# A change to a kernel

A Trainium2 kernel in raw Bass. Each change is traced through the code before it is run; then its result is given, and at the end why.

## The inputs

From the reference program:

~~~python
D_MODEL = 1024
BATCH = 1
SEQ = 256
DEPTH = 2
MLA_HEADS = 8
MLA_NOPE = 64
MLA_ROPE = 32
MLA_QK = MLA_NOPE + MLA_ROPE
MLA_V = 64
MLA_Q_RANK = 384
MLA_KV_RANK = 256
ROPE_BASE = 10000.0
Q_BLOCK = 128
GLA_HEADS = 4
GLA_DK = 64
GLA_DV = 128
GLA_GATE_RANK = 16
GLA_TAU = 16.0
GLA_CHUNK = 64
S5_CH = 512
S5_GROUP = 16
S5_GROUPS = S5_CH // S5_GROUP
S5_STATE = 64
S5_DT_MIN = 0.001
S5_DT_MAX = 0.1
N_BRANCH = 3
BRANCH_W = 512
D_FF = 4 * D_MODEL
EPS = 1e-6
IN_SIZES = (MLA_Q_RANK, MLA_KV_RANK, MLA_ROPE,
            GLA_HEADS * GLA_DK, GLA_HEADS * GLA_DK, GLA_HEADS * GLA_DV, GLA_GATE_RANK, GLA_HEADS * GLA_DV,
            S5_CH,
            N_BRANCH * D_MODEL)
D_IN = sum(IN_SIZES)
DEPTH_2 = 1
HEAD_DIM = 64
HEADS_PER_GROUP = 8
DILATED_GROUPS = ((128, 1), (512, 4), (2048, 16))
N_GROUPS = len(DILATED_GROUPS)
N_ATTN_HEADS = N_GROUPS * HEADS_PER_GROUP
ATTN_W = N_ATTN_HEADS * HEAD_DIM
ATTN_OUT_W = HEADS_PER_GROUP * HEAD_DIM
BLOCK = 128
RMS_EPS = 1e-6
def setup_inputs(seed=0):
    out = dict(first_inputs(seed))
    for name, value in second_inputs(seed + 1).items():
        if name != "x":
            out[name + "_2"] = value
    return out
def setup_inputs(seed=0):
    import zlib
    import numpy as np
    out = dict(_drawn_inputs(seed))
    spreads = {}
    factors = {'mla_q_norm_g': 8.0,
     'mla_kv_norm_g': 8.0,
     'mla_q_head_g': 8.0,
     'mla_k_head_g': 8.0,
     'gla_b_gate': 2.752,
     'gla_out_g': 5.876,
     's5_lam_re': 64.0,
     's5_b_re': 3.423,
     's5_b_im': 3.375,
     's5_c_re': 3.444,
     's5_c_im': 3.448,
     's5_b_glu': 48.772,
     'gate_b': 8.0,
     'rel_bias_table_2': 8.005,
     'b_glu_2': 18.075,
     'b_dw_2': 9.731,
     'b_conv_ln_2': 18.719,
     'b_conv_out_2': 12.407,
     'g_post_ffn_2': 8.524,
     'g_pre_mix_2': 6.216,
     'g_conv_ln_2': 6.663,
     'g_post_mix_2': 7.252}
    for name, (base, spread) in spreads.items():
        noise = np.random.default_rng([zlib.crc32(name.encode()), seed]).standard_normal(out[name].shape)
        drawn = base * np.exp(spread * noise) if base else spread * noise
        out[name] = __import__('jax').numpy.asarray(drawn.astype(out[name].dtype))
    for name, factor in factors.items():
        out[name] = (out[name] * factor).astype(out[name].dtype)
    return out
~~~

## The kernel

This version passes the check below. Parts that the changes do not touch are left out, as marked.

~~~python
import numpy as np
P = 128
T = 256
NT = T // P
DM = 1024
KD = DM // P
DEPTH = 2
HEADS, NOPE, ROPE, VD = 8, 64, 32, 64
QK = NOPE + ROPE
QR, KVR = 384, 256
GH, GDK, GDV, GRANK, CHUNK = 4, 64, 128, 16, 64
S5C, S5G, S5I, S5N = 512, 32, 16, 64
SJ = S5G * S5N // P
# ... lines 14 to 30 left out
SLAB = 1024
RING = 3
ROWS = {}
# ... lines 34 to 39 left out
        ROWS[name] = (at, n)
        at += n
    return at
N_ROWS = _rows()
# ... lines 44 to 106 left out
SPLIT = ("w_in_z", "w_out", "w_ff1", "w_ff2")
# ... lines 108 to 113 left out
def build(nc, A, consts_dram, oneh_dram, where, out_dram, scratch):
# ... lines 115 to 121 left out
    A = dict(A, w_in_z=A["w_in"])
    SLABS = first_slabs()
    NS = len(SLABS)
    SPN = split_counts(SLABS, SPLIT)
    def is_split(slab):
        return slab[0] in SPLIT
    def is_split2(slab):
        return slab[0] in SPLIT2
    I_Z, I_GV, I_UQ, I_UKV, I_GATE = 0, 19, 23, 27, 29
    I_BRB, I_GLU, I_BRA, I_BRC, I_OUT, I_FF = 53, 57, 59, 63, 67, 75
# ... lines 132 to 142 left out
    with ctx:
        def sb(name, shape, dt=f32, c=ctx):
            return c.enter_context(nc.sbuf_tensor(name, shape, dt))
        def sem(name):
            return ctx.enter_context(nc.semaphore(name))
        def sig(name, per, base=0):
            return Signal(sem(name), per, base)
        xt = sb("xt", [P, NT, DM])
# ... lines 151 to 156 left out
        w_hi = [sb(f"w_hi{i}", [P, SLAB], f32r) for i in range(RING)]
        w_lo = [sb(f"w_lo{i}", [P, SLAB], f32r) for i in range(RING)]
        sq = sb("sq", [P, KD, T])
        cst = sb("cst", [P, consts_dram.shape[1]])
# ... lines 161 to 166 stand in the diff
        cols = sb("cols", [P, P])
        def C(name, p0=0, p1=P):
            at, n = where[name]
            return cst[p0:p1, at:at + n]
# ... lines 171 to 184 left out
        nb = sb("nb", [P, 8], c=first)
# ... lines 186 to 215 left out
        ps = ctx.enter_context(nc.psum_tensor("ps", [P, 8 * 512], f32))
        def bank(i):
            return ps[:, 512 * i:512 * i + 512]
        P_DT, P_LR, P_TH, P_TA, P_R, P_FRE, P_FIM, P_X0, P_X1, P_X2, P_N, P_F, P_A, P_SQ = range(14)
# ... lines 220 to 222 left out
        def SP(i):
            return bank(2)[:, SJ * i:SJ * i + SJ]
# ... lines 225 to 228 left out
        PG = [bank(i) for i in range(PG_BANKS)]
        PO = bank(2)
        PY = bank(3)
        PA = [bank(4 + i) for i in range(4)]
        PAall = ps[:, 2048:4096]
        NP = KD // 2
        def piece(x, p):
            return x[:, 2 * p:2 * p + 2, :]
        def tok(x, i):
            return x[:, i // 2, 512 * (i % 2):512 * (i % 2) + 512]
# ... lines 239 to 242 left out
        def ps_piece(p):
            return PAall[:, 2 * T * p:2 * T * p + 2 * T].rearrange("p (a t) -> p a t", t=T)
        def ps_half(k, b):
            at = 2048 * (k - 1) + DM * b
# ... lines 247 to 253 stand in the diff
        evac = sig("evac", NU, 1)
        act_step = sig("act_step", STEPS_ACT)
        dve_step = sig("dve_step", STEPS_DVE)
        consts_in = sig("consts_in", 0)
        x_in = [sig(f"x_in{b}", 0) for b in range(NT)]
        vec_in = sig("vec_in", 16 * (len(ROWS) + 2))
        mat_in = sig("mat_in", 16 * 6)
        vec_T = sig("vec_T", 1)
        cols_ok = sig("cols_ok", 1)
# ... lines 263 to 269 stand in the diff
        ml_ok = sig("ml_ok", NP)
# ... lines 271 to 330 left out
        x_end = sig("x_end", NP, NP)
        stored = sig("stored", 0)
        def up_at(c):
            return I_FF if c == 0 else I_FF + 4 * c - 2
        def down_at(c):
            return I_FF + 4 * c + (4 if c < NCH - 1 else 2)
# ... lines 337 to 345 stand in the diff
        L = DEPTH
        J_GLU, J_Q, J_K, J_V, J_GATE, J_CO, J_AO, J_MO, J_FF = 0, 16, 28, 40, 52, 68, 76, 80, 88
# ... lines 348 to 409 left out
        def col2(name, i=0):
            at = ROWS2[name][0] + i
# ... lines 412 to 418 stand in the diff
            return J_FF + 6 * c + (8 if c < NC2 - 1 else 4)
# ... lines 420 to 424 left out
        def norm_rows(act, A_, l, k, b, ready):
# ... lines 426 to 428 left out
            A_(tok(sqt, 2 * b), tok(xt, 2 * b), ACT.Square, accum_out=c[0]).then_inc(norm_sq.s, 1)
            act.wait_ge(norm_sq.s, norm_sq(l, n + 1))
            A_(c[1], c[0], ACT.Identity, scale=1.0 / DM, bias=C("eps")).then_inc(norm_ln.s, 1)
            act.wait_ge(*ready(2 * b + 1))
            A_(tok(sqt, 2 * b + 1), tok(xt, 2 * b + 1), ACT.Square, accum_out=c[2]).then_inc(norm_sq.s, 1)
            act.wait_ge(norm_sq.s, norm_sq(l, n + 2))
            act.wait_ge(norm_ln.s, norm_ln(l, n + 1))
# ... lines 436 to 446 stand in the diff
                    dve.wait_ge(ht_ps.s, ht_ps(l, j // 2 + 1))
                ins = V.tensor_scalar(hN[:, j, :], ps_h(j), gain_col(gain, j), None, ALU.mult)
                if j % 2:
                    ins.then_inc(hf_ok.s, 1)
        def norm_lo(dve, stt, l, gain_col, gain, at=0):
            for j in range(KD):
                if j % 2 == 0:
                    dve.wait_ge(hh_ok.s, hh_ok(l, at + j // 2 + 1))
                ins = stt(h_lo[:, j, :], ps_h(j), gain_col(gain, j), h_hi[:, j, :],
                          ALU.mult, ALU.subtract)
# ... lines 457 to 467 stand in the diff
            act.wait_ge(hf_ok.s, hf_ok(l, at + p + 1))
            A_(piece(h_hi, p), ps_piece(p), ACT.Copy).then_inc(mh_ok.s, 1)
        def merged(dve, tt, stt, l, first_slab, g, other, at, factor):
            for p in range(NP + 1):
                if p < NP:
                    dve.wait_ge(used.s, used(l, first_slab + p + 1))
# ... lines 474 to 476 left out
                if p:
                    dve.wait_ge(mh_ok.s, mh_ok(l, p))
                    tt(piece(h_lo, p - 1), ps_piece(p - 1), piece(h_hi, p - 1), ALU.subtract).then_inc(ml_ok.s, 1)
        def down(MM, l, w, f, k, first_k, last_k, blocks=(0, 1)):
            by_rows(MM, l, w, f_hi[f], f_lo[f], k, first_k, last_k, ps_tok, blocks)
        def by_rows(MM, l, w, f_h, f_l, k, first_k, last_k, out, blocks=(0, 1)):
# ... lines 483 to 494 stand in the diff
            for k in range(KD - RING):
# ... lines 496 to 503 left out
        def second_vectors(sp):
            for name, (at, n) in ROWS2.items():
                src = A[name + "_2"][0:1].rearrange("o (j p) -> (o j) p", p=P)
                sp.dma_start(rows[at:at + n, :], src).then_inc(vec2_in.s, 16)
# ... lines 508 to 519 left out
        def second_band(sp, part):
            n = 6
            band = bass.AP(scratch.tensor, 384 * n * part, [[1, P], [384, n], [1, 2 * P]])
            sp.dma_start(BB[:, n * part:n * part + n, :], band).then_inc(bb_in.s, 16)
        def sp_second(sp):
# ... lines 525 to 536 stand in the diff
                        spread = bass.AP(A[name].tensor, 0, [[0, P], [1, DM]])
                        sp.dma_start(gp[:, r, :], spread).then_inc(gp_in.s, 16)
                if i == 2:
                    sp.wait_ge(x_end.s, x_end(L, 0))
            for b in range(NT):
                sp.wait_ge(post_ok.s, 4 + 2 * b + 2)
                sp.dma_start(out_dram[0, P * b:P * b + P, :], xt[:, b, :]).then_inc(stored.s, 16)
            sp.wait_ge(stored.s, 16 * NT)
        def pool_second(pool):
            for i in range(N2):
                _, _, kt, _, n = SL2[i]
# ... lines 548 to 556 stand in the diff
            step = [0]
            def link(ins):
                step[0] += 1
                ins.then_inc(step2_a.s, 1)
                act.wait_ge(step2_a.s, step[0])
            def prep(upto):
                while ready[0] < min(upto, N2):
                    i = ready[0]
                    ready[0] += 1
# ... lines 566 to 574 stand in the diff
                for n, (o, i, f, kw) in enumerate(writes):
                    ins = A_(o, i, f, **kw)
                    if n == len(writes) - 1:
                        ins.then_inc(evac.s, 1)
            def rms(src, n, dst, eps="eps"):
                act.preload_act_table_set("natural_log_exp_and_others")
                link(A_(dst, src, ACT.Ln, scale=1.0 / n, bias=C(eps)))
                return A_(dst, dst, ACT.Exp, scale=-0.5)
            def pre_norm(k):
# ... lines 584 to 591 stand in the diff
                    if j % 2:
                        ins.then_inc(hh_ok.s, 1)
            def post_norm(k, slab):
                act.preload_act_table_set("natural_log_exp_and_others")
                for b in range(NT):
                    if b == 0:
                        act.wait_ge(tm_out.s, tm_out(L, 3 * k - 1))
                    else:
                        act.wait_ge(used.s, used(L, slab + 1))
                    c = slice(16 + b, 17 + b)
                    link(A_(sqt[:, b, :], ps_half(k, b), ACT.Square, accum_out=nt[:, c]))
                    link(A_(nt[:, c], nt[:, c], ACT.Ln, scale=1.0 / DM, bias=C("eps4" if k == 1 else "eps")))
# ... lines 604 to 613 stand in the diff
                    act.wait_ge(glu_ok.s, j - 1)
                evacuate(V_GLU + j, J_GLU + 2 * j + 1, [
                    (fr[:, j % 2, 0, :], b[:, 0, :], ACT.Identity, dict(bias=col2("b_glu", j))),
                    (fr[:, j % 2, 1, :], b[:, 1, :], ACT.Tanh, dict(scale=0.5, bias=nb2[:, j:j + 1]))])
            for r, (V0, J0, dst) in enumerate(((V_Q, J_Q, q2), (V_K, J_K, k2))):
                for u in range(6):
                    src = PG[(V0 + u) % 3].rearrange("p (n c) -> p n c", c=P)
# ... lines 621 to 629 left out
            A_(rs[:, T:2 * T], PY[:, 0:T], ACT.Copy, scale=1.0 / DM).then_inc(mu_ok.s, 1)
# ... lines 631 to 638 left out
            def take_pair(pr):
                act.wait_ge(pv2_ps.s, pr + 1)
                A_(o2[:, pr, :].rearrange("p (n c) -> p n c", c=P), o2_ps(pr), ACT.Copy).then_inc(o2_ok.s, 1)
            exps(0)
            act.wait_ge(ln_ps.s, 1)
            rms(PY[:, 0:T], DM, rs[:, 0:T], "eps_ln").then_inc(ln_rs.s, 1)
            for n in range(16):
# ... lines 646 to 649 left out
                A_(PT2[n % 2][:, 0:w], ps[:, PT_AT:PT_AT + w], ACT.Copy).then_inc(pt2_ok.s, 1)
# ... lines 651 to 656 left out
                if n in (2, 3):
                    for j in range(4 * (n - 2), 4 * (n - 2) + 4):
                        A_(sq[:, j, :], CA[:, j, :], ACT.Tanh, scale=0.5, bias=nb2[:, 8 + j:9 + j]).then_inc(lnt_ok.s, 1)
# ... lines 660 to 672 left out
            for p in range(NP):
                merged_hi(act, A_, L, NP, p)
                prep(J_MO + p + 1)
# ... lines 676 to 682 stand in the diff
                u = V_FF + 2 * c
                th, gt, up_ = ffb[c % 2]
                evacuate(u, up2_at(c) + 1, [(gt, pair(u % 3), ACT.Copy, {}),
# ... lines 686 to 689 left out
        def dve_second(dve):
            V = nc.vector
            step = [0]
            def link(ins):
                step[0] += 1
                ins.then_inc(step2_d.s, 1)
                dve.wait_ge(step2_d.s, step[0])
# ... lines 697 to 700 left out
            def post_norm(k):
                for i in range(4):
# ... lines 703 to 706 left out
                    stt(y, y, nt[:, 16 + b:17 + b], gp[:, k - 1, 512 * (i % 2):512 * (i % 2) + 512],
                        ALU.mult, ALU.mult).then_inc(post_pr.s, 1)
# ... lines 709 to 716 stand in the diff
                dve.wait_ge(evac.s, evac(L, V_GLU + j + 1))
                stt(Up[:, j, CONVW - 1:], fr[:, j % 2, 1, :], 1.0, fr[:, j % 2, 0, :], ALU.add, ALU.mult)\
# ... lines 719 to 781 left out
            dve.wait_ge(evac.s, evac(L, V_CO + 4))
            stt(gc, gc, 1.0, hN[:, :, :], ALU.add, ALU.mult).then_inc(co_ok.s, 1)
            dve.wait_ge(co_ok.s, 1)
# ... lines 785 to 792 stand in the diff
                dve.wait_ge(evac.s, evac(L, V_FF + 2 * c + 2))
                if c >= 2:
                    dve.wait_ge(used.s, used(L, down2_at(c - 2) + 2))
# ... lines 796 to 798 left out
                stt(f_lo[c % 2][:, :, :], gt, 0.5, f_hi[c % 2][:, :, :], ALU.mult, ALU.subtract).then_inc(ff2_ok.s, 1)
            post_norm(2)
        def pe_second(pe):
            MM = nc.tensor.matmul
            ones = C("ones")
            def split_mm(out, w, x, first_k, last_k, skip=False):
                MM(out, w[0], x[0], start=first_k, stop=False, skip_group_check=skip)
                MM(out, w[0], x[1], start=False, stop=False, skip_group_check=skip)
# ... lines 807 to 813 stand in the diff
            def product32(i, out, c0, x, fresh=None):
                w, _ = weights(i)
                kt = SL2[i][2]
                for k in range(kt):
                    if fresh is not None and k % 2 == 0:
                        pe.wait_ge(hf_ok.s, hf_ok(L, NP * fresh + k // 2 + 1))
                    last = MM(out, w[:, k, c0:c0 + P], x[:, k, :], start=k == 0, stop=k == kt - 1)
                return last
            def free(u):
                pe.wait_ge(evac.s, evac(L, max(u - PG_BANKS + 1, 0)))
            def product(i, out, c0, x_hi, x_lo, fresh=None):
                wh, wl = weights(i)
                kt = SL2[i][2]
                for k in range(kt):
                    if fresh is not None and k % 2 == 0:
                        pe.wait_ge(hl_ok.s, hl_ok(L, NP * fresh + k // 2 + 1))
# ... lines 830 to 832 left out
            def token_major(out, w, half):
                for b in range(NT):
                    tb = slice(P * b, P * b + P)
                    for k in range(4):
                        x, first_k = 4 * half + k, half == 0 and k == 0 and b == 0
# ... lines 838 to 846 left out
            def tiles(J0, V0, lo, hi):
                for t in range(lo, hi):
# ... lines 849 to 856 left out
                    last.then_inc(used.s, 1)
# ... lines 858 to 925 left out
            def up(c):
                for s in range(2):
                    u = V_FF + 2 * c + s
                    free(u)
                    for m in range(2):
                        product(up2_at(c) + 2 * s + m, pair(u % 3)[:, m, :], 0, h_hi, h_lo,
                                fresh=None if c or s or m else 1).then_inc(used.s, 1)
# ... lines 933 to 947 left out
        def _(sp):
            sp.wait_ge(rows_zero.s, 1)
            sp.dma_start(cst[:, :], consts_dram).then_inc(consts_in.s, 16)
            for b in range(NT):
                sp.dma_start(xt[:, b, :], A["x"][0, P * b:P * b + P, :]).then_inc(x_in[b].s, 16)
            for l in range(DEPTH):
                one = slice(l, l + 1)
                def vectors(v):
                    one = slice(v, v + 1)
                    for name, (at, n) in ROWS.items():
                        src = A[name][one]
                        if name.startswith("s5_lam"):
                            src = src.rearrange("o (j g) n -> (o j) (g n)", g=2)
                        elif name == "s5_d":
                            src = src.rearrange("o (q g) i -> (o q) (g i)", q=4)
                        elif "head_g" in name:
                            pass
                        else:
                            src = src.rearrange("o (j p) -> (o j) p", p=P)
                        sp.dma_start(rows[at:at + n, 0:src.shape[1]], src).then_inc(vec_in.s, 16)
# ... lines 968 to 970 left out
                def load(i):
                    w, r0, kt, c0, n = SLABS[i]
                    src = A[w][one, r0:r0 + kt * P, c0:c0 + n].rearrange("o (k p) n -> (o p) k n", p=P)
# ... lines 974 to 981 stand in the diff
                        for r, name in enumerate(("s5_b_re", "s5_b_im")):
                            for g in range(2):
                                mat = A[name][one].rearrange("o (j g) n i -> (o g) n j i", g=2)[g]
                                sp.dma_start(Bn[64 * g:64 * g + 64, r, :, :], mat).then_inc(mat_in.s, 16)
# ... lines 986 to 992 stand in the diff
                        vectors(0)
                    if i == I_FF + 6:
# ... lines 995 to 1012 left out
        def _(pool):
            for l in range(DEPTH):
                for i in range(NS):
                    _, _, kt, _, n = SLABS[i]
# ... lines 1017 to 1025 stand in the diff
        def _(act):
            step = [0]
            def link(ins, l):
                step[0] += 1
                ins.then_inc(act_step.s, 1)
                act.wait_ge(act_step.s, act_step(l, step[0]))
# ... lines 1032 to 1034 left out
            for l in range(DEPTH):
                step[0] = 0
                ready = [0]
                def prep(upto):
                    while ready[0] < min(upto, NS):
                        i = ready[0]
                        ready[0] += 1
# ... lines 1042 to 1050 stand in the diff
                    act.wait_ge(used.s, used(l, last + 1))
                    for n, (o, i, f, kw) in enumerate(writes):
# ... lines 1053 to 1060 stand in the diff
                        if j % 2:
# ... lines 1062 to 1074 stand in the diff
                        wr = [(Z[:, Z_KPE - 1, :], PG[u % PGF][:, 0:T], ACT.Copy, {}),
                              (Z[0:QK, Z_KPE, :], PG[u % PGF][0:QK, T:2 * T], ACT.Copy, {})]
# ... lines 1077 to 1102 left out
                    if u == 7:
# ... lines 1104 to 1106 left out
                        A_(PA[0], PA[0], ACT.Exp, scale=-0.5).then_inc(lat_rs.s, 1)
# ... lines 1108 to 1110 left out
                for r, dst in enumerate((BT, CT)):
                    act.wait_ge(bc_ps.s, bc_ps(l, r + 1))
                    src = ps[:, 2048:3072]
                    A_(dst[:, :, :, :].rearrange("p r q n -> p (r q n)"), src, ACT.Copy).then_inc(bc_T.s, 1)
# ... lines 1115 to 1194 left out
                def take_pair(pr):
                    act.wait_ge(pv_ps.s, pv_ps(l, pr + 1))
                    A_(o[:, pr, :], PO[:, 0:T], ACT.Copy).then_inc(o_pair.s, 1)
                exps(0)
                for n in range(8):
# ... lines 1200 to 1207 left out
                    A_(PTs[n % 2][:, 0:w], PA[3][:, 0:w], ACT.Copy).then_inc(pt_ok.s, 1)
                    if n == 0:
                        act.wait_ge(evac.s, evac(l, gate_use(5) + 1))
                        A_(G[:, KD:KD + 4, :], G[:, KD:KD + 4, :], ACT.Tanh, scale=0.5).then_inc(gates_t.s, 1)
# ... lines 1212 to 1223 left out
                for p in range(NP):
                    merged_hi(act, A_, l, NP, p)
                    prep(I_OUT + p + 1)
# ... lines 1227 to 1234 stand in the diff
                    evacuate(U_FF + c, up_at(c) + 1,
                             [(fr[:, c % 2, :, :], pair((U_FF + c) % PGF), ACT.Relu, {})])
                prep(NS)
# ... lines 1238 to 1240 left out
        def _(dve):
# ... lines 1242 to 1244 left out
            def link(ins):
                step[0] += 1
                ins.then_inc(dve_step.s, 1)
                dve.wait_ge(dve_step.s, dve_step(lay[0], step[0]))
# ... lines 1249 to 1258 left out
            for l in range(DEPTH):
                step[0] = 0
                lay[0] = l
# ... lines 1262 to 1281 stand in the diff
                lim = cols[:, ROWS["s5_lam_im"][0]:ROWS["s5_lam_im"][0] + SJ]
                link(V.tensor_scalar(SS(S_LRE), cols[:, a:a + SJ], -1e-4, None, ALU.min))
                mul(SP(P_LR), SS(S_LRE), SP(P_DT))
# ... lines 1285 to 1436 left out
                for n in (1, 2):
                    src = d1 if n == 1 else d0[:, 1, :, :]
# ... lines 1439 to 1470 left out
                def maxima(n):
# ... lines 1472 to 1475 left out
                    diag = s2[:, :, w - P:w]
# ... lines 1477 to 1511 left out
                for p in range(NP):
                    dve.wait_ge(used.s, used(l, I_BRB + p + 1))
# ... lines 1514 to 1517 left out
                for p in range(NP):
                    dve.wait_ge(used.s, used(l, I_BRA + p + 1))
# ... lines 1520 to 1524 left out
                for i in range(4):
                    if i < 3:
                        dve.wait_ge(tm_out.s, tm_out(l, i + 1))
# ... lines 1528 to 1535 stand in the diff
                    dve.wait_ge(evac.s, evac(l, U_FF + c + 1))
                    if c >= 2:
                        dve.wait_ge(used.s, used(l, down_at(c - 2) + 2))
# ... lines 1539 to 1541 left out
                    if l == DEPTH - 1 and c == C_TAB:
                        dve.wait_ge(brow_ps.s, 1)
                        V.tensor_copy(brow, PY[0:24, 0:384]).then_inc(brow_ok.s, 1)
                    if l == DEPTH - 1 and c == C_TAB + 1:
                        dve.wait_ge(cols2_ps.s, 1)
                        V.tensor_copy(cols[:, 0:N_ROWS2], PY[:, 256:256 + N_ROWS2]).then_inc(cols2_ok.s, 1)
                        V.tensor_copy(wc[:, :, :].rearrange("p j k -> p (j k)"), PY[:, 0:KD * CONVW]).then_inc(cols2_ok.s, 1)
                        dve.wait_ge(cols2_ok.s, 2)
                        a = ROWS2["b_glu"][0] + KD
                        V.tensor_scalar(nb2[:, 0:8], cols[:, a:a + 8], 0.5, None, ALU.mult).then_inc(cols2_ok.s, 1)
                        a = ROWS2["b_conv_ln"][0]
                        V.tensor_scalar(nb2[:, 8:16], cols[:, a:a + 8], 0.5, None, ALU.mult).then_inc(cols2_ok.s, 1)
                for i in range(4):
                    if i < 3:
                        dve.wait_ge(tm_out.s, tm_out(l, 3 + i + 1))
                    else:
                        dve.wait_ge(used.s, used(l, NS))
                    tt(tok(xt, i), ps_tok(i), tok(xt, i), ALU.add).then_inc(x_end.s, 1)
# ... lines 1560 to 1562 left out
        def _(pe):
            MM = nc.tensor.matmul
            def split_mm(out, w, x, first_k, last_k, skip=False):
                a = MM(out, w[0], x[0], start=first_k, stop=False, skip_group_check=skip)
                MM(out, w[0], x[1], start=False, stop=False, skip_group_check=skip)
# ... lines 1568 to 1579 stand in the diff
                        pe.wait_ge(hf_ok.s, hf_ok(l, NP * fresh + k // 2 + 1))
                    last = MM(out, w[:, k, c0:c0 + n], x[:, x0 + k, :], start=k == 0, stop=k == kt - 1)
                return last
# ... lines 1583 to 1589 stand in the diff
                        pe.wait_ge(hl_ok.s, hl_ok(l, NP * fresh + k // 2 + 1))
                    last = split_mm(out, (wh[:, k, c0:c0 + n], wl[:, k, c0:c0 + n]),
                                    (x_hi[:, x0 + k, :], x_lo[:, x0 + k, :]), k == 0, k == kt - 1)
                return last
            def token_major(out, w, half):
                for b in range(NT):
                    tb = slice(P * b, P * b + P)
                    for k in range(4):
                        x, first_k = 4 * half + k, half == 0 and k == 0 and b == 0
# ... lines 1599 to 1604 left out
            for l in range(DEPTH):
# ... lines 1606 to 1610 left out
                def gates(lo, hi):
                    for i in range(lo, hi):
# ... lines 1613 to 1616 left out
                        product32(l, I_GATE + i, pair(u % PGF)[:, i % 2, :], 0, P, hN).then_inc(used.s, 1)
# ... lines 1618 to 1620 left out
                nc.tensor.transpose(PY[:, 0:N_ROWS], rows[0:N_ROWS, :], C("ident", 0, N_ROWS)[:, 0:N_ROWS])
                nc.tensor.transpose(PY[:, P:P + SJ], dtr[:, 2:2 + P], C("ident", 0, SJ)[:, 0:SJ])\
                    .then_inc(vec_T.s, 1)
                x_to_h(pe, l, 0, 1)
                for t, (c0, n) in enumerate(Z_COLS):
# ... lines 1626 to 1630 left out
                    product(l, i, out, 0, n, h_hi, h_lo, fresh=None if t else 0).then_inc(used.s, 1)
# ... lines 1632 to 1675 left out
                def outputs(h):
                    g, j0 = h // 2, 2 * (h % 2)
                    WA, WB, WC, WD = W4[h % 2]
# ... lines 1679 to 1681 left out
                    terms = ((0, WB), (1, WC))
# ... lines 1683 to 1708 left out
                for s in range(2):
# ... lines 1710 to 1719 left out
                    for b in range(NT):
                        tb = slice(P * b, P * b + P)
# ... lines 1722 to 1739 left out
                        last = nc.tensor.transpose(PO[:, c:c + P], e3[:, t, P * b:P * b + P], C("ident"))
# ... lines 1741 to 1856 left out
                for s in range(2):
# ... lines 1858 to 1862 left out
                    last.then_inc(used.s, 1)
# ... lines 1864 to 1871 left out
                def up(c):
                    for m in range(2):
# ... lines 1874 to 1877 left out
                        product(l, i, pair((U_FF + c) % PGF)[:, m, :], 0, P, h_hi, h_lo,
                                fresh=None if c or m else 1).then_inc(used.s, 1)
                up(0)
                for c in range(NCH):
                    if l == DEPTH - 1 and c == C_TAB:
                        pe.wait_ge(tab_in.s, 16 * 8)
                        MM(PY[0:24, 0:384], tabl, oneh, start=True, stop=True).then_inc(brow_ps.s, 1)
                    if l == DEPTH - 1 and c == C_TAB + 1:
# ... lines 1886 to 1890 left out
                        nc.tensor.transpose(PY[:, 256:256 + N_ROWS2], rows[0:N_ROWS2, :],
                                            C("ident", 0, N_ROWS2)[:, 0:N_ROWS2]).then_inc(cols2_ps.s, 1)
# ... lines 1893 to 1895 left out
                    for blocks in (((0, 1),) if c < NCH - 1 else ((0,), (1,))):
                        for k in range(2):
# ... lines 1898 to 1904 stand in the diff
ROWS2 = {}
# ... lines 1906 to 1952 left out
def kernel(**inputs):
# ... lines 1954 to 1962 left out
    for name in _INS + _INS2:
        a = _np.ascontiguousarray(inputs[name])
        arrays[f"in_{name}_dram"] = a
        A[name] = nc.dram_tensor(f"in_{name}_dram", a.shape, _mybir.dt.from_np(a.dtype), kind="ExternalInput").ap()
# ... lines 1967 to 1973 left out
~~~

## The check

Each version is built for the chip and then run in the instruction-level simulator with its race detector on. The run must end, and the outputs must be finite and agree with the reference within bounds. A version can fail by a data race, a semaphore race, a deadlock, NaN or inf, wrong values, a read of memory that it has not written, or a refusal by the build. The simulator fills memory that was never written with NaN and refuses most reads of bytes that still belong to an earlier tile.

## Change 1, to the kernel above

~~~diff
--- before.py
+++ after.py
@@ -161,6 +161,7 @@
         raw = [sb(f"raw{i}", [P, SLAB]) for i in range(RING)]
         rs = sb("rs", [P, 2 * T])
         nt = sb("nt", [P, 20])
+        diag = [rs[:, P * b:P * b + P] for b in range(NT)]
         sqt = sq[:, :, :].rearrange("p a t -> p (a t)").rearrange("p (b n) -> p b n", b=NT)
         fr = sb("fr", [P, 2, 2, T])
         rows = sb("rows", [P, P])
@@ -247,7 +248,11 @@
             return ps[:, at:at + DM]
         def ps_h(j):
             return PAall[:, T * j:T * j + T]
-        loaded = [sig(f"loaded{i}", 16 * len(range(i, NS, RING))) for i in range(RING)]
+        loaded = [sem(f"loaded{i}") for i in range(RING)]
+        def load_sem(l, i):
+            return loaded[(NS * l + i) % RING]
+        def load_count(l, i):
+            return 16 * ((NS * l + i) // RING + 1)
         hi_done = sig("hi_done", SPN[NS])
         lo_done = sig("lo_done", SPN[NS], 1)
         used = sig("used", NS, 1)
@@ -263,7 +268,7 @@
         norm_sq = sig("norm_sq", 8)
         norm_ln = sig("norm_ln", 8)
         norm_rs = sig("norm_rs", 4)
-        xs_ok = sig("xs_ok", 8)
+        dg_ok = sig("dg_ok", 4)
         ht_ps = sig("ht_ps", 2 * NP)
         tm_out = sig("tm_out", 6)
         mh_ok = sig("mh_ok", NP)
@@ -337,9 +342,9 @@
         def col(name, i=0, p0=0, p1=P):
             at = ROWS[name][0] + i
             return cols[p0:p1, at:at + 1]
-        def slab_w(i, part):
+        def slab_w(l, i, part):
             w, r0, kt, c0, n = SLABS[i]
-            return part[i % RING][:, 0:kt * n].rearrange("p (k n) -> p k n", k=kt)
+            return part[(NS * l + i) % RING][:, 0:kt * n].rearrange("p (k n) -> p k n", k=kt)
         SL2 = second_slabs()
         N2 = len(SL2)
         SPN2 = split_counts(SL2, SPLIT2)
@@ -412,7 +417,7 @@
             return cols[:, at:at + 1]
         def slab2(i, part):
             w, r0, kt, c0, n = SL2[i]
-            return part[i % RING][:, 0:kt * n].rearrange("p (k n) -> p k n", k=kt)
+            return part[(NS * L + i) % RING][:, 0:kt * n].rearrange("p (k n) -> p k n", k=kt)
         def up2_at(c):
             return J_FF if c == 0 else J_FF + 6 * c - 2
         def down2_at(c):
@@ -436,11 +441,8 @@
             A_(c[3], c[2], ACT.Ln, scale=1.0 / DM, bias=c[1]).then_inc(norm_ln.s, 1)
             act.wait_ge(norm_ln.s, norm_ln(l, n + 2))
             A_(c[3], c[3], ACT.Exp, scale=-0.5).then_inc(norm_rs.s, 1)
-        def norm_scale(dve, V, l, k, b):
-            c = 4 * (2 * k + b) + 3
-            dve.wait_ge(norm_rs.s, norm_rs(l, 2 * k + b + 1))
-            for i in (2 * b, 2 * b + 1):
-                V.tensor_scalar(tok(sqt, i), tok(xt, i), nt[:, c:c + 1], None, ALU.mult).then_inc(xs_ok.s, 1)
+            act.wait_ge(norm_rs.s, norm_rs(l, 2 * k + b + 1))
+            A_(diag[b], C("ident"), ACT.Copy, scale=c[3]).then_inc(dg_ok.s, 1)
         def norm_h(dve, V, l, gain_col, gain):
             for j in range(KD):
                 if j % 2 == 0:
@@ -457,11 +459,10 @@
                 if j % 2:
                     ins.then_inc(hl_ok.s, 1)
         def x_to_h(pe, l, k, b):
+            pe.wait_ge(dg_ok.s, dg_ok(l, 2 * k + b + 1))
             for j in range(KD):
-                if j % 4 == 0:
-                    pe.wait_ge(xs_ok.s, xs_ok(l, 4 * k + 2 * b + j // 4 + 1))
-                last = nc.tensor.transpose(PAall[:, T * j + P * b:T * j + P * b + P], sqt[:, b, P * j:P * j + P],
-                                           C("ident"))
+                last = nc.tensor.matmul(PAall[:, T * j + P * b:T * j + P * b + P], xt[:, b, P * j:P * j + P],
+                                        diag[b], start=True, stop=True)
                 if b == 1 and j % 2:
                     last.then_inc(ht_ps.s, 1)
         def merged_hi(act, A_, l, at, p):
@@ -483,12 +484,15 @@
             wh, wl = (x[:, 0, :] for x in w)
             for b in blocks:
                 tb = slice(P * b, P * b + P)
-                for x, y, n in ((f_h, wh, 0), (f_h, wl, 1), (f_l, wh, 2)):
-                    for h in range(2):
-                        last = MM(out(2 * b + h), x[:, k, tb], y[:, 512 * h:512 * h + 512],
-                                  start=first_k and n == 0, stop=last_k and n == 2, skip_group_check=True)
-                        if last_k and n == 2 and 2 * b + h < 3:
-                            last.then_inc(tm_out.s, 1)
+                terms = ((f_h, wh, 0), (f_h, wl, 1), (f_l, wh, 2))
+                order = [(t, h) for t in terms for h in range(2)]
+                if last_k:
+                    order = [(t, h) for h in range(2) for t in terms]
+                for (x, y, n), h in order:
+                    last = MM(out(2 * b + h), x[:, k, tb], y[:, 512 * h:512 * h + 512],
+                              start=first_k and n == 0, stop=last_k and n == 2, skip_group_check=True)
+                    if last_k and n == 2 and 2 * b + h < 3:
+                        last.then_inc(tm_out.s, 1)
             if NT - 1 in blocks:
                 last.then_inc(used.s, 1)
         def projection(pe, MM, l, weights):
@@ -525,12 +529,14 @@
             for i in range(N2):
                 w, r0, kt, c0, n = SL2[i]
                 j = i - RING
-                if j < 0 or is_split2(SL2[j]):
-                    sp.wait_ge(lo_done.s, lo_done(L, SPN2[max(j + 1, 0)]))
+                if j < 0:
+                    sp.wait_ge(lo_done.s, lo_done(L - 1, SPN[NS + j + 1]))
+                elif is_split2(SL2[j]):
+                    sp.wait_ge(lo_done.s, lo_done(L, SPN2[j + 1]))
                 else:
                     sp.wait_ge(used.s, used(L, j + 1))
                 src = A[w + "_2"][0, r0:r0 + kt * P, c0:c0 + n].rearrange("(k p) n -> p k n", p=P)
-                sp.dma_start(slab2(i, raw), src).then_inc(loaded[i % RING].s, 16)
+                sp.dma_start(slab2(i, raw), src).then_inc(load_sem(L, i), 16)
                 if i == J_CO:
                     sp.wait_ge(conv_ok.s, 1)
                     for r, name in enumerate(("g_post_mix_2", "g_post_ffn_2")):
@@ -548,9 +554,9 @@
                 if not is_split2(SL2[i]):
                     continue
                 pool.wait_ge(hi_done.s, hi_done(L, SPN2[i + 1]))
-                pool.wait_ge(used.s, used(L, max(i - RING + 1, 0)))
-                nc.gpsimd.tensor_tensor(out=w_lo[i % RING][:, 0:kt * n], in0=raw[i % RING][:, 0:kt * n],
-                                        in1=w_hi[i % RING][:, 0:kt * n], op=ALU.subtract).then_inc(lo_done.s, 1)
+                pool.wait_ge(used.s, used(L, i - RING + 1))
+                nc.gpsimd.tensor_tensor(out=w_lo[(NS * L + i) % RING][:, 0:kt * n], in0=raw[(NS * L + i) % RING][:, 0:kt * n],
+                                        in1=w_hi[(NS * L + i) % RING][:, 0:kt * n], op=ALU.subtract).then_inc(lo_done.s, 1)
         def act_second(act):
             A_ = nc.scalar.activation
             ready = [0]
@@ -566,9 +572,9 @@
                     if not is_split2(SL2[i]):
                         continue
                     _, _, kt, _, n = SL2[i]
-                    act.wait_ge(loaded[i % RING].s, loaded[i % RING](L, 16 * (i // RING + 1)))
-                    act.wait_ge(used.s, used(L, max(i - RING + 1, 0)))
-                    A_(w_hi[i % RING][:, 0:kt * n], raw[i % RING][:, 0:kt * n], ACT.Copy).then_inc(hi_done.s, 1)
+                    act.wait_ge(load_sem(L, i), load_count(L, i))
+                    act.wait_ge(used.s, used(L, i - RING + 1))
+                    A_(w_hi[(NS * L + i) % RING][:, 0:kt * n], raw[(NS * L + i) % RING][:, 0:kt * n], ACT.Copy).then_inc(hi_done.s, 1)
             def evacuate(u, last, writes):
                 prep(last + RING)
                 act.wait_ge(used.s, used(L, last + 1))
@@ -584,8 +590,10 @@
                 for b in range(NT):
                     norm_rows(act, A_, L, k - 1, b,
                               lambda i: (x_end.s, x_end(L, i + 1 - NP)) if k == 1 else (post_ok.s, i + 1))
-            def h_rounded(k, gain):
+            def h_rounded(k, gain, upto):
                 for j in range(KD):
+                    if j == 4:
+                        prep(upto)
                     if j % 2 == 0:
                         act.wait_ge(ht_ps.s, ht_ps(L, NP * k + j // 2 + 1))
                     ins = A_(h_hi[:, j, :], ps_h(j), ACT.Copy, scale=col2(gain, j))
@@ -604,10 +612,10 @@
                     A_(nt[:, c], nt[:, c], ACT.Exp, scale=-0.5).then_inc(post_rs.s, 1)
                     if b == 0:
                         prep(slab + 3)
+            prep(1)
             pre_norm(1)
             act.wait_ge(cols2_ok.s, 4)
-            prep(2)
-            h_rounded(0, "g_pre_mix")
+            h_rounded(0, "g_pre_mix", 2)
             for j in range(KD):
                 b = pair((V_GLU + j) % 3)
                 if j >= 2:
@@ -676,7 +684,7 @@
             prep(J_FF)
             post_norm(1, J_FF - 1)
             pre_norm(2)
-            h_rounded(1, "g_pre_ffn")
+            h_rounded(1, "g_pre_ffn", J_FF + 3)
             for c in range(NC2):
                 if c >= 2:
                     act.wait_ge(ff2_ok.s, c - 1)
@@ -709,8 +717,6 @@
                     dve.wait_ge(post_pr.s, 4 * (k - 1) + i + 1)
                     tt(tok(xt, i), tok(xt, i), y, ALU.add).then_inc(post_ok.s, 1)
             dve.wait_ge(cols2_ok.s, 4)
-            norm_scale(dve, V, L, 0, 0)
-            norm_scale(dve, V, L, 0, 1)
             norm_lo(dve, stt, L, col2, "g_pre_mix")
             link(V.memset(Up[:, :, 0:CONVW - 1], 0.0))
             def glu(j):
@@ -785,8 +791,6 @@
             merged(dve, tt, stt, L, J_AO, g, gc, 0, 1.0)
             dve.wait_ge(gp_in.s, 32)
             post_norm(1)
-            norm_scale(dve, V, L, 1, 0)
-            norm_scale(dve, V, L, 1, 1)
             norm_lo(dve, stt, L, col2, "g_pre_ffn", NP)
             for c in range(NC2):
                 th, gt, up_ = ffb[c % 2]
@@ -807,7 +811,7 @@
                 return MM(out, w[1], x[0], start=False, stop=last_k, skip_group_check=skip)
             def weights(i):
                 if not is_split2(SL2[i]):
-                    pe.wait_ge(loaded[i % RING].s, loaded[i % RING](L, 16 * (i // RING + 1)))
+                    pe.wait_ge(load_sem(L, i), load_count(L, i))
                     return slab2(i, raw), None
                 pe.wait_ge(lo_done.s, lo_done(L, SPN2[i + 1]))
                 return slab2(i, w_hi), slab2(i, w_lo)
@@ -974,8 +978,10 @@
                     if i == 2:
                         sp.wait_ge(x_end.s, x_end(l, 0))
                     j = i - RING
-                    if j < 0 or is_split(SLABS[j]):
-                        sp.wait_ge(lo_done.s, lo_done(l, SPN[max(j + 1, 0)]))
+                    if j < 0:
+                        sp.wait_ge(lo_done.s, lo_done(l - 1, SPN[NS + j + 1]) if l else 1)
+                    elif is_split(SLABS[j]):
+                        sp.wait_ge(lo_done.s, lo_done(l, SPN[j + 1]))
                     else:
                         sp.wait_ge(used.s, used(l, j + 1))
                     if i == 4:
@@ -986,7 +992,7 @@
                         for r, name in enumerate(("s5_c_re", "s5_c_im")):
                             mat = A[name][one].rearrange("o (q g) i n -> (o g i) q n", q=4)
                             sp.dma_start(Cn[:, r, :, :], mat).then_inc(mat_in.s, 16)
-                    sp.dma_start(slab_w(i, raw), src).then_inc(loaded[i % RING].s, 16)
+                    sp.dma_start(slab_w(l, i, raw), src).then_inc(load_sem(l, i), 16)
                 for i in range(NS):
                     load(i)
                     if i == 1 and l == 0:
@@ -1017,9 +1023,9 @@
                     if not is_split(SLABS[i]):
                         continue
                     pool.wait_ge(hi_done.s, hi_done(l, SPN[i + 1]))
-                    pool.wait_ge(used.s, used(l, max(i - RING + 1, 0)))
-                    nc.gpsimd.tensor_tensor(out=w_lo[i % RING][:, 0:kt * n], in0=raw[i % RING][:, 0:kt * n],
-                                            in1=w_hi[i % RING][:, 0:kt * n], op=ALU.subtract)\
+                    pool.wait_ge(used.s, used(l, i - RING + 1 if l else max(i - RING + 1, 0)))
+                    nc.gpsimd.tensor_tensor(out=w_lo[(NS * l + i) % RING][:, 0:kt * n], in0=raw[(NS * l + i) % RING][:, 0:kt * n],
+                                            in1=w_hi[(NS * l + i) % RING][:, 0:kt * n], op=ALU.subtract)\
                       .then_inc(lo_done.s, 1)
             pool_second(pool)
         @block.scalar
@@ -1042,9 +1048,9 @@
                         if not is_split(SLABS[i]):
                             continue
                         _, _, kt, _, n = SLABS[i]
-                        act.wait_ge(loaded[i % RING].s, loaded[i % RING](l, 16 * (i // RING + 1)))
-                        act.wait_ge(used.s, used(l, max(i - RING + 1, 0)))
-                        A_(w_hi[i % RING][:, 0:kt * n], raw[i % RING][:, 0:kt * n], ACT.Copy)\
+                        act.wait_ge(load_sem(l, i), load_count(l, i))
+                        act.wait_ge(used.s, used(l, i - RING + 1 if l else max(i - RING + 1, 0)))
+                        A_(w_hi[(NS * l + i) % RING][:, 0:kt * n], raw[(NS * l + i) % RING][:, 0:kt * n], ACT.Copy)\
                             .then_inc(hi_done.s, 1)
                 def evacuate(u, last, writes):
                     prep(last + RING)
@@ -1053,8 +1059,10 @@
                         ins = A_(o, i, f, **kw)
                         if n == len(writes) - 1:
                             ins.then_inc(evac.s, 1)
-                def h_rounded(k, gain):
+                def h_rounded(k, gain, upto):
                     for j in range(KD):
+                        if j == 4:
+                            prep(upto)
                         if j % 2 == 0:
                             act.wait_ge(ht_ps.s, ht_ps(l, NP * k + j // 2 + 1))
                         ins = A_(h_hi[:, j, :], ps_h(j), ACT.Copy, scale=col(gain, j))
@@ -1062,13 +1070,13 @@
                             ins.then_inc(hh_ok.s, 1)
                 def x_ready(i):
                     return (x_end.s, x_end(l, i + 1 - NP)) if l else (x_in[i // 2].s, 16)
+                prep(1)
                 norm_rows(act, A_, l, 0, 0, x_ready)
                 act.wait_ge(vec_in.s, vec_in(l, vec_in.per))
                 A_(dtr[:, 0:2], dtr[:, 0:2], ACT.Exp).then_inc(dt_row.s, 1)
                 norm_rows(act, A_, l, 0, 1, x_ready)
-                prep(2)
                 act.wait_ge(cols_ok.s, cols_ok(l, 1))
-                h_rounded(0, "norm1_g")
+                h_rounded(0, "norm1_g", 2)
                 for u in range(10):
                     n = 2 if u < 9 else 1
                     if u == Z_KPE // 2:
@@ -1227,8 +1235,8 @@
                 prep(I_FF)
                 for b in range(NT):
                     norm_rows(act, A_, l, 1, b, lambda i: (x_mid.s, x_mid(l, i + 1)))
-                    prep(I_FF + 2)
-                h_rounded(1, "norm2_g")
+                    prep(I_FF + 1)
+                h_rounded(1, "norm2_g", I_FF + 2)
                 for c in range(NCH):
                     if c >= 2:
                         act.wait_ge(ff_sq.s, ff_sq(l, c - 1))
@@ -1262,20 +1270,19 @@
                 mul = lambda o, a, b: link(tt(o, a, b, ALU.mult))
                 add = lambda o, a, b: link(tt(o, a, b, ALU.add))
                 sub = lambda o, a, b: link(tt(o, a, b, ALU.subtract))
-                norm_scale(dve, V, l, 0, 0)
                 dve.wait_ge(dt_row.s, dt_row(l, 1))
                 V.tensor_copy(dtr[:, 2:2 + P].rearrange("j (g n) -> j g n", g=2),
                               dtr[:, 0:2].unsqueeze(2).to_broadcast([SJ, 2, 64])).then_inc(dt_b.s, 1)
                 dve.wait_ge(vec_T.s, vec_T(l, 1))
-                link(V.tensor_copy(cols[:, 0:N_ROWS], PY[:, 0:N_ROWS]))
-                link(V.tensor_copy(SP(P_DT), PY[:, P:P + SJ]))
+                V.tensor_copy(cols[:, 0:N_ROWS], PY[:, 0:N_ROWS]).then_inc(cols_ok.s, 1)
+                V.tensor_copy(SP(P_DT), PY[:, P:P + SJ])
                 a = ROWS["gate_b"][0]
-                link(V.tensor_scalar(cols[:, N_ROWS:N_ROWS + 24], cols[:, a:a + 24], 0.5, None, ALU.mult))
-                link(V.tensor_scalar(nb[:, 0:2], cols[:, ROWS["gla_b_gate"][0]:ROWS["gla_b_gate"][0] + 2],
-                                     -1.0, None, ALU.mult))
-                V.tensor_scalar(nb[:, 2:6], cols[:, ROWS["s5_b_glu"][0]:ROWS["s5_b_glu"][0] + 4],
-                                0.5, None, ALU.mult).then_inc(cols_ok.s, 1)
-                norm_scale(dve, V, l, 0, 1)
+                V.tensor_scalar(cols[:, N_ROWS:N_ROWS + 24], PY[:, a:a + 24], 0.5, None, ALU.mult)
+                V.tensor_scalar(nb[:, 0:2], PY[:, ROWS["gla_b_gate"][0]:ROWS["gla_b_gate"][0] + 2],
+                                -1.0, None, ALU.mult)
+                link(V.tensor_scalar(nb[:, 2:6], PY[:, ROWS["s5_b_glu"][0]:ROWS["s5_b_glu"][0] + 4],
+                                     0.5, None, ALU.mult))
+                dve.wait_ge(cols_ok.s, cols_ok(l, 1))
                 norm_lo(dve, stt, l, col, "norm1_g")
                 norm_h(dve, V, l, col, "norm1_g")
                 a = ROWS["s5_lam_re"][0]
@@ -1528,8 +1535,6 @@
                     else:
                         dve.wait_ge(used.s, used(l, I_OUT + KD))
                     stt(tok(xt, i), ps_out(i), 0.5, tok(xt, i), ALU.mult, ALU.add).then_inc(x_mid.s, 1)
-                norm_scale(dve, V, l, 1, 0)
-                norm_scale(dve, V, l, 1, 1)
                 norm_lo(dve, stt, l, col, "norm2_g", NP)
                 for c in range(NCH):
                     f = fr[:, c % 2, :, :]
@@ -1568,12 +1573,12 @@
                 return MM(out, w[1], x[0], start=False, stop=last_k, skip_group_check=skip)
             def weights(l, i):
                 if not is_split(SLABS[i]):
-                    pe.wait_ge(loaded[i % RING].s, loaded[i % RING](l, 16 * (i // RING + 1)))
-                    return slab_w(i, raw), None
+                    pe.wait_ge(load_sem(l, i), load_count(l, i))
+                    return slab_w(l, i, raw), None
                 pe.wait_ge(lo_done.s, lo_done(l, SPN[i + 1]))
-                return slab_w(i, w_hi), slab_w(i, w_lo)
+                return slab_w(l, i, w_hi), slab_w(l, i, w_lo)
             def product32(l, i, out, c0, n, x, x0=0, fresh=None):
-                w = slab_w(i, raw)
+                w = slab_w(l, i, raw)
                 kt = SLABS[i][2]
                 for k in range(kt):
                     if fresh is not None and k % 2 == 0:
@@ -1583,7 +1588,7 @@
             def free(l, u):
                 pe.wait_ge(evac.s, evac(l, max(u - PGF + 1, 0)))
             def product(l, i, out, c0, n, x_hi, x_lo, x0=0, fresh=None):
-                wh, wl = slab_w(i, w_hi), slab_w(i, w_lo)
+                wh, wl = slab_w(l, i, w_hi), slab_w(l, i, w_lo)
                 kt = SLABS[i][2]
                 for k in range(kt):
                     if fresh is not None and k % 2 == 0:
@@ -1898,7 +1903,7 @@
                             down(MM, l, weights(l, down_at(c) + k), c % 2, k, c == 0 and k == 0,
                                  c == NCH - 1 and k == 1, blocks)
             pe_second(pe)
-STEPS_ACT, STEPS_DVE = 5, 212
+STEPS_ACT, STEPS_DVE = 5, 209
 TWO_PI = (6.28125, 0.0019350051879882812, 3.019915981956753e-07)
 HD2, ATTN_W, CONVW, FFN2 = 64, 1536, 31, 2816
 EPS_LN = 1e-5
~~~

### Trace

1. The diff, in order.
- `diag` adds two f32 [128,128] views of `rs` (columns 0:128 and 128:256).
- `loaded` becomes three plain semaphores. The slot becomes (NS*l+i)%3 and the count 16*((NS*l+i)//3+1).
- `xs_ok` (8 per layer) is replaced by `dg_ok` (4 per layer).
- `slab_w`, `slab2`, and the load, hi and lo lines move to rotated slots of `raw`, `w_hi`, `w_lo`.
- `norm_scale` on DVE is removed. ACT writes `diag[b]`.
- `x_to_h` becomes a matmul of `xt` by `diag[b]` into `PAall` (banks 4 to 7), gated by `dg_ok`.
- `by_rows` reorders its six matmuls on the last k.
- SP waits for the first three slabs of a layer move to the preceding layer's `lo_done`.
- `prep` calls move, some inside `h_rounded` at j==4.
- DVE reads `PY` directly for three bias products; `cols_ok` is raised earlier; STEPS_DVE becomes 209.

2. Ring. With l=1, i=0, the previous occupant of slot NS%3 is slab NS-3 of layer 0. SP waits `lo_done(l - 1, SPN[NS + j + 1])` with j=-3, thus SPN[NS-2], which covers slab NS-3. The final slabs are FF slabs in SPLIT, so ACT and Pool are their raw readers and Pool's increment follows `hi_done`. i=2 gives SPN[NS]. At l=0 the wait is 1, the base. Raw reuse closes. For `w_hi`, `used(l, i - RING + 1)` with i=0 is two short of the layer boundary, so slab NS-3 is consumed. Counts: the n-th use of a slot expects 16n and one load is in flight per slot, so no increments mix.

3. Can the earlier `prep(1)` deadlock? At l=1 it needs slab NS-3 used and slab 0 loaded. Neither needs ACT's next norm. SP holds only at i==2 for `x_end(l, 0)`, which DVE produces without that norm. `prep(2)` at j==4 needs slab NS-2 used and slab 1, loaded before that hold. In the second part `prep(J_FF + 3)` needs use of slabs through J_FF-1, done before `post_norm(1)` ends. No cycle.

4. Operand legality and values. `A_(diag[b], C("ident"), ACT.Copy, scale=c[3])` takes SBUF operands and a [P,1] scale, and waits `norm_rs` first. The matmul has f32 operands from SBUF, 128 output columns inside one bank, start and stop both true. Result [p, t] = sum over t' of xt[t', p]*diag[t', t], the scaled transpose. Two j values and two b values share a bank, and each start clears bits, yet no group there accumulates afterwards, so the data stays, as the Trainium skill's PSUM page says: `first_mm` clears bits, not data. Values are right.

5. `by_rows` on the last k: order is h=0 terms 0,1,2, then h=1 terms 0,1,2. For `first_k` false no start is issued. Increments of `tm_out` still come at n==2, three in total over both blocks, now one half-row earlier for h=0. DVE then reads the bank of h=0 while PE writes that of h=1. The halves are 512 columns each, hence separate banks. Closed.

6. Earlier `cols_ok`. It now fires after the copy of `cols` alone. Who orders ACT's reads of `nb` and `cols[:, N_ROWS:]`? The following DVE `link` waits for the `nb` product before `norm_lo`. PE's first fresh product waits `hl_ok`, and ACT's `evacuate` waits `used`. So those readers come after. The three products read `PY` rather than `cols`, removing their dependence on the copy. Links removed: four; added: one; 212-3=209. Closed.

7. Which orders went away with `norm_scale`? Formerly `xs_ok` came from DVE instructions that stood after all four of
`tt(tok(xt, i), ps_tok(i), tok(xt, i), ALU.add).then_inc(x_end.s, 1)`.
So PE's first write of the next `x_to_h` also followed DVE's reads of `ps_tok(0..3)`. Now the printed gate is `pe.wait_ge(dg_ok.s, dg_ok(l, 2 * k + b + 1))`.

8. Run that for k=0, b=0, l=1. ACT's `x_ready(1)` gives `x_end(1, 2-NP)`; with NP=4 that is two adds of layer 0. ACT squares blocks 0 and 1, finishes the scale and writes `diag[0]`, giving the first `dg_ok` of the layer. The adds i=2 and i=3 are not in this chain.

9. Which banks? `x_to_h` with b=0 writes `PAall[:, T*j : T*j + 128]` for j=0..7, hence columns 0 to 1919 of `PAall`, all of banks 4 to 7. The definition of `ps_tok` is left out. `ps_half` for k=2 starts at 2048, and the FF up products hold `pair(...)` while `PY` (bank 3) takes the table products between downs, so the down accumulators sit in banks 4 to 7, one bank per i.

10. Timing of the last down. Blocks run ((0,),(1,)): block 0 finishes, its two adds go ahead, and ACT builds `diag[0]` while PE runs block 1. After block 1, DVE waits `used(l, NS)` and only then reads `ps_tok(3)`. PE meets `x_to_h(l+1, 0, 0)` with `dg_ok` probably already met and writes bank 6 (j=4,5) and bank 7 (j=6,7). The adds i=2,3 read those same bytes. The skill's PSUM page says two engines on one bank and quadrant are not arbitrated and must be guarded by a semaphore.

11. Might another PE wait cover it? The `rows`/`dtr` transposes need DVE's `dt_b`, which follows the adds, but the call for b=0 and the waits near it are left out; the printed `x_to_h(pe, l, 0, 1)` stands after those transposes, so b=0 probably stands before them. At the entry of the second part no `dt_b` exists, and `dg_ok` for b=0 there rests on `x_end(L, 2 - NP)`, again two adds. Its call is in left-out lines too. The b=1 call is safe, since its chain includes all four adds.

12. At k=1 the output projection is in banks 0 to 3 by `ps_half(1, b)` in the second part, and presumably likewise in the first, so b=0 writes to banks 4 to 7 meet nobody there. The second part's `rs` readers end before `post_ok`, and `diag[b]` is rewritten only after PE's `ht_ps` of the earlier norm. `xt` read by PE is covered through ACT's wait on both adds of that block.

13. Weighing: ring, deadlock, values and step counts close. The one order that the removed DVE step supplied and the new gate does not is the drain of banks 6 and 7 before PE's b=0 transposes of the next layer and of the second part. The forecast is a data race between PE's write and DVE's read there. The doubt lies in an unprinted PE wait that might cover both places.

Verdict before the run: it fails with a data race (chance of passing: 27 in 100).

### Result

The version failed with a data race.

~~~text
PsumBankConflict: PSUM bank conflict (core 0): PE WRITE(ps) and the earlier DVE READ(ps) both use PSUM bank 6, partitions 0-31, and nothing orders them: the earlier instruction is DVE instruction #470 and engine PE is only synchronized with DVE instructions through #469.
Prior Instruction I-4914 : DVE TensorTensor wait:S[tm_out]>=6 out=[dt.float32@xt_set+1024:[[2048, 128], [1, 512]]] in=[dt.float32@ps_set+3072:[[4096, 128], [1, 512]], dt.float32@xt_set+1024:[[2048, 128], [1, 512]]] op=AluOpType.add  update:S[x_end]++1
Current Instruction I-9167 :  PE Matmult out=[dt.float32@ps_set+3072:[[4096, 128], [1, 128]]] in=[dt.float32@rs_set:[[512, 128], [1, 128]], dt.float32@xt_set+512:[[2048, 128], [1, 128]]] start_tensor_calc=True stop_tensor_calc=True tile_size=(128, 128) tile_position=(0, 0) 
~~~

## Trying a fix

Steps 8 to 10 found it. `ps_set+3072` is bank 6; DVE #470 (`tm_out` >= 6, `xt_set+1024`) is the add i=2; the PE write is `x_to_h` with j=4, b=0. DVE #469 closes what `dg_ok` covers. A repair must hold banks 6 and 7 for adds 2 and 3.

~~~diff
--- before.py
+++ after.py
@@ -462,4 +462,6 @@
             pe.wait_ge(dg_ok.s, dg_ok(l, 2 * k + b + 1))
             for j in range(KD):
+                if j == 4 and l and k == 0 and b == 0:
+                    pe.wait_ge(x_end.s, x_end(l, 0))
                 last = nc.tensor.matmul(PAall[:, T * j + P * b:T * j + P * b + P], xt[:, b, P * j:P * j + P],
                                         diag[b], start=True, stop=True)
~~~

`x_end(l, 0)` counts all four adds of the preceding layer, so banks 6 and 7 are read before PE writes them; banks 4 and 5 stay under `dg_ok`. The second part enters with l=L and is covered too. The adds need only matmuls issued earlier, so no cycle arises, and later `x_end` increments follow this wait. The remaining risk is a second fault in layer 1 or the second part. Chance of passing: 82 in 100.

The patched version passed the check.

The patched version passed, so with this wait the check finds no race at either entry; it was not run on a chip. It cures the fault: PE now waits for the four adds before j=4. That orders slightly more than bank 6 needs, since j=4 and j=5 also wait for the add i=3 of bank 7; this overlap is given up. Bank 7 and the second part's entry were not tested alone.

## Why change 1 failed

The rule, from the message and the Trainium skill's PSUM page, is that two engines on one bank and quadrant need a semaphore between them. Before the change, `xs_ok` gave it: `norm_scale` stood behind all four adds in DVE's in-order queue. A chip would be exposed too: the page says the hardware does not arbitrate, and colliding readers mostly get wrong data.

The trace in hindsight. Steps 7, 8 and 10 decided it.
- Step 5, "one half-row earlier": the h=0 increment moves from the fifth matmul of the six to the third, two matmuls earlier.
- Step 8, "squares blocks 0 and 1": it squares halves 0 and 1 of token block 0.
- Step 9, "columns 0 to 1919": b=0 writes 8*128 = 1024 of those, the first 128 of every 256.

Step 9 guessed `ps_tok`, and step 11 guessed where the b=0 call stands. The message settles bank 6 for i=2 and that no other PE wait covers the first layer boundary. Bank 7, and the same fault at the second part's entry, are likely, but no run showed either. The patched version's wait before j=4 also precedes the writes to bank 7, and its `l` condition holds at the second part's entry too, if the left-out call there passes L. Step 12's `rs` readers and first-part output banks also rest on left-out lines.

To carry over. When a gate moves from one engine's in-order queue to another engine, list which earlier accesses of the old engine the old gate also ordered, by bank and quadrant in PSUM and by bytes in SBUF. Then check that the new chain, or another wait, orders each of them that conflicts with an access behind the gate.
